# A change to a kernel

A Trainium2 kernel in Tile. Each change is traced through the code before it is run; then its result is given, and at the end why.

## The inputs

From the reference program:

~~~python
D_MODEL = 2048
BATCH = 1
SEQ = 512
DEPTH = 1
D_MIX = D_MODEL
ATTN_WIDTH = D_MIX // 2
CONV_WIDTH = D_MIX - ATTN_WIDTH
HEAD_DIM = 128
N_ATTN_HEADS = ATTN_WIDTH // HEAD_DIM
CONV_KERNEL = 31
Q_BLOCK = 128
RMS_EPS = 1e-6
LN_EPS = 1e-5
IN_SPLITS = [ATTN_WIDTH, 2 * ATTN_WIDTH, 3 * ATTN_WIDTH, 4 * ATTN_WIDTH,
             4 * ATTN_WIDTH + CONV_WIDTH, 4 * ATTN_WIDTH + 2 * CONV_WIDTH]
D_IN = 4 * ATTN_WIDTH + 3 * CONV_WIDTH
kernel_name = "hybrid_stickbreak_conformer_layer"
_drawn_inputs = setup_inputs
def setup_inputs(seed: int = 0) -> dict:
    key = jax.random.key(seed)
    ks = jax.random.split(key, 11)
    x = jax.random.normal(ks[0], (BATCH, SEQ, D_MODEL), jnp.float32)
    g_pre = 1.0 + 0.02 * jax.random.normal(ks[1], (D_MODEL,), jnp.float32)
    w_in = jax.random.normal(ks[2], (D_MODEL, D_IN), jnp.float32) * D_MODEL ** -0.5
    conv_w = jax.random.normal(ks[3], (CONV_KERNEL, 1, CONV_WIDTH), jnp.float32) * CONV_KERNEL ** -0.5
    conv_b = 0.02 * jax.random.normal(ks[4], (CONV_WIDTH,), jnp.float32)
    ln_g = 1.0 + 0.02 * jax.random.normal(ks[5], (CONV_WIDTH,), jnp.float32)
    ln_b = 0.02 * jax.random.normal(ks[6], (CONV_WIDTH,), jnp.float32)
    w_pw2 = jax.random.normal(ks[7], (CONV_WIDTH, CONV_WIDTH), jnp.float32) * CONV_WIDTH ** -0.5
    b_pw2 = 0.02 * jax.random.normal(ks[8], (CONV_WIDTH,), jnp.float32)
    w_out = jax.random.normal(ks[9], (D_MIX, D_MODEL), jnp.float32) * D_MIX ** -0.5
    g_post = 1.0 + 0.02 * jax.random.normal(ks[10], (D_MODEL,), jnp.float32)
    return {"x": x, "g_pre": g_pre, "w_in": w_in, "conv_w": conv_w, "conv_b": conv_b,
            "ln_g": ln_g, "ln_b": ln_b, "w_pw2": w_pw2, "b_pw2": b_pw2,
            "w_out": w_out, "g_post": g_post}
def setup_inputs(seed=0):
    import zlib
    import numpy as np
    out = dict(_drawn_inputs(seed))
    spreads = {}
    factors = {'conv_b': 2.804, 'ln_g': 4.752, 'ln_b': 5.604, 'b_pw2': 3.722, 'g_post': 4.055}
    for name, (base, spread) in spreads.items():
        noise = np.random.default_rng([zlib.crc32(name.encode()), seed]).standard_normal(out[name].shape)
        drawn = base * np.exp(spread * noise) if base else spread * noise
        out[name] = __import__('jax').numpy.asarray(drawn.astype(out[name].dtype))
    for name, factor in factors.items():
        out[name] = (out[name] * factor).astype(out[name].dtype)
    return out
~~~

## The kernel

This version passes the check below.

~~~python
import math
from collections import deque
from contextlib import ExitStack, nullcontext
from functools import partial
import concourse.bass as bass
import concourse.tile as tile
from concourse import mybir
from concourse._compat import with_exitstack
from concourse.masks import make_identity
F32 = mybir.dt.float32
F32R = mybir.dt.float32r
AF = mybir.ActivationFunctionType
ALU = mybir.AluOpType
P = 128
S = 512
D = 2048
KT = D // P
NT = S // P
WID = 1024
CT = WID // P
NH = 8
TAPS = 31
RMS_EPS = 1e-6
LN_EPS = 1e-5
QK_SCALE = 1.0 / math.sqrt(128.0)
LN_EXP = "natural_log_exp_and_others"
C_Q, C_K, C_V, C_ZA, C_U, C_G, C_ZC = (i * WID for i in range(7))
Z_OFF = {3: 0, 2: 512, 0: 896, 1: 1024}
A_OFF = {0: 0, 1: 512, 3: 896, 2: 1024}
ZW = 1280
SOFTMAX_TICKS, SPLIT_TICKS = 4, 2
LATER = 300
SUMS_FROM = 8
@with_exitstack
def hybrid_layer(
    ctx: ExitStack,
    tc: tile.TileContext,
    x: bass.AP,
    g_pre: bass.AP,
    w_in: bass.AP,
    conv_w: bass.AP,
    conv_b: bass.AP,
    ln_g: bass.AP,
    ln_b: bass.AP,
    w_pw2: bass.AP,
    b_pw2: bass.AP,
    w_out: bass.AP,
    g_post: bass.AP,
    out: bass.AP,
):
    nc = tc.nc
    xf = x.flatten_outer_dims()
    of = out.flatten_outer_dims()
    const = ctx.enter_context(tc.tile_pool(name="const", bufs=1))
    act8 = ctx.enter_context(tc.tile_pool(name="act8", bufs=8))
    raws = ctx.enter_context(tc.tile_pool(name="raws", bufs=2))
    his = ctx.enter_context(tc.tile_pool(name="his", bufs=2))
    los = ctx.enter_context(tc.tile_pool(name="los", bufs=2))
    t2p = ctx.enter_context(tc.tile_pool(name="t2p", bufs=32))
    small = ctx.enter_context(tc.tile_pool(name="small", bufs=4))
    dram = ctx.enter_context(tc.tile_pool(name="dram", bufs=1, space=bass.MemoryType.DRAM))
    mmp = ctx.enter_context(tc.tile_pool(name="mmp", bufs=4, space=bass.MemoryType.PSUM))
    start = ExitStack()
    trp = start.enter_context(tc.tile_pool(name="trp", bufs=4, space=bass.MemoryType.PSUM))
    early = start.enter_context(tc.tile_pool(name="early", bufs=1))
    att = ExitStack()
    def t2(name, dt=F32):
        return t2p.tile([P, S], dt, tag="t2", name=name)
    def late(name, dt=F32):
        return late_pool.tile([P, S], dt, tag="late", name=name)
    def mm(name):
        return mmp.tile([P, S], F32, tag="mm", name=name)
    def f32(ap):
        return ap.bitcast(F32)
    def split(hi, lo, src, scale=None):
        if scale is None:
            nc.scalar.activation(hi, src, AF.Copy)
            nc.vector.tensor_tensor(out=lo, in0=src, in1=f32(hi), op=ALU.subtract)
        else:
            nc.scalar.activation(hi, src, AF.Copy, scale=scale)
            nc.vector.scalar_tensor_tensor(
                out=lo, in0=src, scalar=scale, in1=f32(hi), op0=ALU.mult, op1=ALU.subtract
            )
    def rsqrt_table(y, v):
        nc.scalar.activation(y, v, AF.Ln)
        nc.scalar.activation(y, y, AF.Exp, scale=-0.5)
    def rsqrt_step(y, v, t):
        if v.shape[1] == 1:
            nc.vector.scalar_tensor_tensor(
                out=t, in0=y, scalar=v, in1=y, op0=ALU.mult, op1=ALU.mult
            )
        else:
            nc.vector.tensor_tensor(out=t, in0=y, in1=y, op=ALU.mult)
            nc.vector.tensor_tensor(out=t, in0=t, in1=v, op=ALU.mult)
        nc.vector.tensor_scalar(out=t, in0=t, scalar1=-0.5, scalar2=1.5, op0=ALU.mult, op1=ALU.add)
        nc.vector.tensor_tensor(out=y, in0=y, in1=t, op=ALU.mult)
    def rsqrt(y, v, t):
        rsqrt_table(y, v)
        rsqrt_step(y, v, t)
    nc.scalar.preload_act_table_set(LN_EXP)
    ident = const.tile([P, P], F32, name="ident")
    make_identity(nc, ident)
    pick = const.tile([4, 4, P], F32R, name="pick")
    for j in range(4):
        nc.gpsimd.tensor_copy(pick[:, j, :], ident[:4, j : j + 1].to_broadcast([4, P]))
    mean_f = const.tile([P, 1], F32, name="mean_f")
    nc.gpsimd.memset(mean_f, 1.0 / WID)
    mean_w = const.tile([P, P], F32R, name="mean_w")
    nc.gpsimd.tensor_copy(mean_w, mean_f.to_broadcast([P, P]))
    xts = []
    def load_x(m):
        tiles = [t2(f"x{m}_{j}") for j in range(4)]
        for j in range(4):
            nc.sync.dma_start(tiles[j], xf[m * P : (m + 1) * P, j * S : (j + 1) * S])
        xts.append(tiles)
    h_hi = [act8.tile([P, 4, S], F32R, tag="act", name=f"h_hi{j}") for j in range(4)]
    h_lo = [act8.tile([P, 4, S], F32R, tag="act", name=f"h_lo{j}") for j in range(4)]
    g_rows = early.tile([4, S], F32, name="g_rows")
    nc.sync.dma_start(g_rows, g_pre.rearrange("(j c) -> j c", j=4))
    load_x(0)
    g_bc = []
    def broadcast_g():
        g_hi, g_lo = (
            early.tile([4, S], F32R, name=f"g_{part}") for part in ("hi", "lo")
        )
        split(g_hi, g_lo, g_rows)
        copies = []
        for j in range(4):
            g_bc.append(t2(f"g_bc{j}"))
            ps = trp.tile([P, S], F32, tag="tr", name=f"g_ps{j}")
            nc.tensor.matmul(ps, pick[:, j, :], g_hi, start=True, stop=False)
            nc.tensor.matmul(ps, pick[:, j, :], g_lo, start=False, stop=True)
            copies.append(lambda j=j, ps=ps: nc.vector.tensor_copy(g_bc[j], ps))
        return copies
    NV = TAPS + 4
    V_CB, V_LG, V_LB, V_PB = TAPS, TAPS + 1, TAPS + 2, TAPS + 3
    vec = const.tile([P, CT, NV], F32, name="vec")
    rows = early.tile([NV, WID], F32, name="rows")
    def load_vectors():
        nc.sync.dma_start(rows[0:TAPS, :], conv_w.rearrange("k o c -> (k o) c"))
        for i, src in ((V_CB, conv_b), (V_LG, ln_g), (V_LB, ln_b), (V_PB, b_pw2)):
            nc.sync.dma_start(rows[i : i + 1, :], src[None, :])
    def turn_vectors():
        ps = trp.tile([P, S], F32, tag="tr", name="vec_ps")
        for c in range(CT):
            nc.tensor.transpose(
                ps[:, c * NV : (c + 1) * NV], rows[:, c * P : (c + 1) * P], ident[:NV, :NV],
            )
        nc.vector.tensor_copy(
            vec, ps[:, : CT * NV].rearrange("p (c v) -> p c v", v=NV)
        )
    sums = [small.tile([P, 4], F32, tag="ss", name=f"ss{m}") for m in range(NT)]
    def square(m, j):
        junk = early.tile([P, S], F32, tag="junk", bufs=2, name=f"junk{m}_{j}")
        nc.scalar.activation(junk, xts[m][j], AF.Square, accum_out=sums[m][:, j : j + 1])
    roots = {}
    def root_table(m):
        v = small.tile([P, 1], F32, tag="v", name=f"v{m}")
        y = small.tile([P, 1], F32, tag="y", name=f"y{m}")
        nc.vector.reduce_sum(out=v, in_=sums[m], axis=mybir.AxisListType.X)
        nc.vector.tensor_scalar(
            out=v, in0=v, scalar1=1.0 / D, scalar2=RMS_EPS, op0=ALU.mult, op1=ALU.add
        )
        rsqrt_table(y, v)
        roots[m] = y, v
    def root(m):
        y, v = roots[m]
        rsqrt_step(y, v, small.tile([P, 1], F32, tag="t", name=f"t{m}"))
        return y
    def scale_x(m, j, y):
        xt = xts[m][j]
        nc.vector.scalar_tensor_tensor(
            out=xt, in0=xt, scalar=y, in1=g_bc[j], op0=ALU.mult, op1=ALU.mult
        )
    def turn_x(m, j):
        ps = trp.tile([P, S], F32, tag="tr", name=f"xT{m}_{j}")
        for i in range(4):
            cs = slice(i * P, (i + 1) * P)
            nc.tensor.transpose(ps[:, cs], xts[m][j][:, cs], ident)
        src = ps.rearrange("p (i t) -> p i t", i=4)
        ms = slice(m * P, (m + 1) * P)
        hi, lo = h_hi[j][:, :, ms], h_lo[j][:, :, ms]
        nc.scalar.activation(hi, src, AF.Copy)
        return lambda: nc.vector.tensor_tensor(out=lo, in0=src, in1=f32(hi), op=ALU.subtract)
    floor = [0]
    def stream(src, kn, name, ahead=2000):
        ahead = min(ahead, tc.cur_priority - floor[0])
        with tc.high_priority(offset=ahead) if ahead > 0 else nullcontext():
            raw, hi, lo = fetch(src, kn, name)
            split(hi, lo, raw)
        return hi, lo
    def fetch(src, kn, name):
        n = src.shape[1]
        raw = raws.tile([P, kn, n], F32, tag="raw", name=f"r_{name}")
        hi = his.tile([P, kn, n], F32R, tag="hi", name=f"h_{name}")
        lo = los.tile([P, kn, n], F32R, tag="lo", name=f"l_{name}")
        nc.sync.dma_start(raw, src.rearrange("(k p) c -> p k c", p=P))
        return raw, hi, lo
    steps = []
    latest = [None]
    class Step:
        def __init__(self, load, units):
            self.load, self.units = load, units
    def mm3(ps, w, a, first, last):
        (wh, wl), (ah, al) = w, a
        nc.tensor.matmul(ps, wh, ah, start=first, stop=False)
        nc.tensor.matmul(ps, wh, al, start=False, stop=False)
        latest[0] = nc.tensor.matmul(ps, wl, ah, start=False, stop=last).ins
    def h_at(k, lo=0, hi=S):
        return h_hi[k // 4][:, k % 4, lo:hi], h_lo[k // 4][:, k % 4, lo:hi]
    def pair(c0, post, name):
        ps = {}
        def unit(half, i):
            def go(w):
                hi, lo = w
                if half == 0:
                    ps[i] = mm(f"{name}_{i}")
                cs = slice(i * P, (i + 1) * P)
                for k in range(8):
                    mm3(
                        ps[i], (hi[:, k, cs], lo[:, k, cs]), h_at(half * 8 + k),
                        half == 0 and k == 0, half == 1 and k == 7,
                    )
                if half == 1:
                    post(i, ps[i])
            return go
        for half in range(2):
            src = w_in[half * 1024 : (half + 1) * 1024, c0 : c0 + 256]
            steps.append(Step(
                lambda src=src, half=half: stream(src, 8, f"{name}{half}"),
                [unit(half, 0), unit(half, 1)],
            ))
    bgq = deque()
    sig, conv = {}, {}
    def post_g(c):
        def post(i, ps):
            sig[c + i] = t2(f"sig{c + i}")
            nc.scalar.activation(sig[c + i], ps, AF.Sigmoid)
        return post
    def post_u(c):
        def post(i, ps):
            ct = c + i
            hg = hgp.tile([P, TAPS - 1 + S], F32, tag="hg", name=f"hg{ct}")
            nc.gpsimd.memset(hg[:, : TAPS - 1], 0.0)
            nc.vector.tensor_tensor(out=hg[:, TAPS - 1 :], in0=ps, in1=sig.pop(ct), op=ALU.mult)
            acc = t2(f"acc{ct}")
            conv[ct] = acc
            bgq.append(lambda: nc.vector.tensor_scalar(
                out=acc, in0=hg[:, 0:S], scalar1=vec[:, ct, 0:1],
                scalar2=vec[:, ct, V_CB : V_CB + 1], op0=ALU.mult, op1=ALU.add,
            ))
            for j in range(1, TAPS):
                bgq.append(lambda j=j: nc.vector.scalar_tensor_tensor(
                    out=acc, in0=hg[:, j : j + S], scalar=vec[:, ct, j : j + 1], in1=acc,
                    op0=ALU.mult, op1=ALU.add,
                ))
            bgq.append(lambda: add_to_sum(ct))
        return post
    s_hi, s_lo = {}, {}
    ln_sums = {}
    def add_to_sum(c):
        if c == 1:
            ln_sums[0] = t2("ln_sum")
            nc.gpsimd.tensor_tensor(out=ln_sums[0], in0=conv[0], in1=conv[1], op=ALU.add)
        elif c > 1:
            nc.gpsimd.tensor_tensor(out=ln_sums[0], in0=ln_sums[0], in1=conv[c], op=ALU.add)
    def mean_of(src, name):
        hi, lo = late(f"{name}_hi", F32R), late(f"{name}_lo", F32R)
        split(hi, lo, src)
        ps = op2.tile([P, S], F32, tag="o2", name=f"ln_{name}")
        nc.tensor.matmul(ps, mean_w, hi, start=True, stop=False)
        nc.tensor.matmul(ps, mean_w, lo, start=False, stop=True)
        return ps
    def layer_norm():
        mu = mean_of(ln_sums[0], "mu")
        yield
        sqs = [late(f"ln_sq{c}") for c in range(CT)]
        for c in range(CT):
            nc.vector.tensor_tensor(out=conv[c], in0=conv[c], in1=mu, op=ALU.subtract)
            nc.scalar.activation(sqs[c], conv[c], AF.Square)
            if c >= 2:
                eng = nc.gpsimd if c % 2 == 0 else nc.vector
                eng.tensor_tensor(out=sqs[c % 2], in0=sqs[c % 2], in1=sqs[c], op=ALU.add)
            yield
        nc.vector.tensor_tensor(out=sqs[0], in0=sqs[0], in1=sqs[1], op=ALU.add)
        var = mean_of(sqs[0], "var")
        v, y, t = late("ln_v"), late("ln_y"), late("ln_t")
        nc.vector.tensor_scalar_add(v, var, LN_EPS)
        tc.keep_in_program_order(nc.scalar.preload_act_table_set(LN_EXP))
        rsqrt(y, v, t)
        yield
        for c in range(CT):
            nc.vector.tensor_tensor(out=conv[c], in0=conv[c], in1=y, op=ALU.mult)
            nc.scalar.activation(
                conv[c], conv[c], AF.Silu, scale=vec[:, c, V_LG : V_LG + 1],
                bias=vec[:, c, V_LB : V_LB + 1],
            )
            yield
        for c in range(CT):
            s_hi[c], s_lo[c] = late(f"s_hi{c}", F32R), t2(f"s_lo{c}", F32R)
            split(s_hi[c], s_lo[c], conv[c])
            yield
    v_hi, v_lo, q_parts, k_parts, o_raw = {}, {}, {}, {}, {}
    heads_ready, ticks = deque(), [0]
    def v_src(chunk, kg):
        return w_in[kg * S : (kg + 1) * S, C_V + chunk * S : C_V + (chunk + 1) * S]
    def v_load(chunk, kg):
        return stream(v_src(chunk, kg), 4, f"v{chunk}{kg}")
    def v_block(chunk, kg, m, ps, w):
        hi, lo = w
        for i in range(4):
            k = kg * 4 + i
            ah, al = h_at(k, m * P, (m + 1) * P)
            first, last = k == 0, k == KT - 1
            nc.tensor.matmul(ps, ah, hi[:, i, :], start=first, stop=False)
            nc.tensor.matmul(ps, ah, lo[:, i, :], start=False, stop=False)
            nc.tensor.matmul(ps, al, hi[:, i, :], start=False, stop=last)
        if kg == 3:
            a, b = t2(f"v_hi{chunk}_{m}", F32R), t2(f"v_lo{chunk}_{m}", F32R)
            v_hi[chunk, m], v_lo[chunk, m] = a, b
            split(a, b, ps)
    def values(chunk):
        ps = {}
        def unit(kg, ms):
            def go(w):
                for m in ms:
                    if kg == 0:
                        ps[m] = mm(f"v{chunk}_{m}")
                    v_block(chunk, kg, m, ps[m], w)
            return go
        for kg in range(4):
            steps.append(Step(
                lambda kg=kg: v_load(chunk, kg), [unit(kg, (0, 1)), unit(kg, (2, 3))]
            ))
    def post_q(h):
        def post(i, ps):
            a, b = t2(f"q_hi{h + i}", F32R), t2(f"q_lo{h + i}", F32R)
            q_parts[h + i] = a, b
            split(a, b, ps, scale=QK_SCALE)
        return post
    def post_k(h):
        def post(i, ps):
            a, b = t2(f"k_hi{h + i}", F32R), t2(f"k_lo{h + i}", F32R)
            k_parts[h + i] = a, b
            split(a, b, ps)
            heads_ready.append((h + i, ticks[0] + 2))
        return post
    def keep_past(t):
        for b in range(NT):
            o = Z_OFF[b] + b * P
            blk = t[:, o : o + P]
            nc.gpsimd.affine_select(
                out=blk, in_=blk, compare_op=ALU.is_gt, fill=0.0, base=0,
                pattern=[[-1, P]], channel_multiplier=1,
            )
    def attend(h):
        (qh, ql), (kh, kl) = q_parts.pop(h), k_parts.pop(h)
        chunk, hs = h // 4, slice((h % 4) * P, (h % 4 + 1) * P)
        z = zp.tile([P, 3 * S], F32, tag="z", name=f"z{h}")
        for b in (3, 2, 0, 1):
            w = (b + 1) * P
            ts = slice(b * P, (b + 1) * P)
            mm3(z[:, Z_OFF[b] : Z_OFF[b] + w], (qh[:, ts], ql[:, ts]), (kh[:, :w], kl[:, :w]),
                True, True)
        t1 = attp.tile([P, ZW], F32, tag="t1", name=f"t1_{h}")
        t3 = attp.tile([P, ZW], F32, tag="t3", name=f"t3_{h}")
        zz = z[:, :ZW]
        tc.keep_in_program_order(nc.scalar.preload_act_table_set(LN_EXP))
        nc.scalar.activation(t1, zz, AF.Abs)
        nc.scalar.activation(t1, t1, AF.Exp, scale=-1.0)
        nc.scalar.activation(t1, t1, AF.Ln, bias=1.0)
        nc.vector.scalar_tensor_tensor(
            out=t1, in0=zz, scalar=0.0, in1=t1, op0=ALU.max, op1=ALU.add
        )
        keep_past(t1)
        for b in range(NT):
            sl = slice(Z_OFF[b], Z_OFF[b] + (b + 1) * P)
            src = t1[:, sl][:, ::-1]
            nc.vector.tensor_tensor_scan(
                out=t3[:, sl][:, ::-1], data0=src, data1=src, initial=0.0,
                op0=ALU.add, op1=ALU.bypass,
            )
        nc.vector.tensor_tensor(out=t3, in0=zz, in1=t3, op=ALU.subtract)
        nc.scalar.activation(t3, t3, AF.Exp)
        keep_past(t3)
        yield
        aps = zp.tile([P, 3 * S], F32, tag="z", name=f"aT{h}")
        for sb in range(NT):
            for b in range(sb, NT):
                o = A_OFF[sb] + (b - sb) * P
                i = Z_OFF[b] + sb * P
                nc.tensor.transpose(aps[:, o : o + P], t3[:, i : i + P], ident)
        ah = attp.tile([P, ZW], F32R, tag="ah", name=f"ah{h}")
        al = attp.tile([P, ZW], F32R, tag="al", name=f"al{h}")
        split(ah, al, aps[:, :ZW])
        yield
        o_ps = op.tile([P, S], F32, tag="o", name=f"o_ps{h}")
        for sb in range(NT):
            w = (NT - sb) * P
            asl = slice(A_OFF[sb], A_OFF[sb] + w)
            mm3(o_ps[:, sb * P :], (v_hi[chunk, sb][:, hs], v_lo[chunk, sb][:, hs]),
                (ah[:, asl], al[:, asl]), sb == 0, sb == NT - 1)
        o_raw[h] = t2(f"o{h}")
        nc.scalar.copy(o_raw[h], o_ps)
        yield
    def attention():
        while True:
            while not heads_ready or ticks[0] < heads_ready[0][1]:
                yield
            h = heads_ready.popleft()[0]
            stages = attend(h)
            for wait in (SOFTMAX_TICKS, SPLIT_TICKS, 0):
                next(stages)
                for _ in range(wait):
                    yield
    def post_za(h):
        def post(i, ps):
            sz = t2(f"sz{h + i}")
            nc.scalar.activation(sz, ps, AF.Silu)
            o = o_raw[h + i]
            nc.gpsimd.tensor_tensor(out=o, in0=o, in1=sz, op=ALU.mult)
        return post
    szc = {}
    def post_zc(c):
        def post(i, ps):
            szc[c + i] = t2(f"szc{c + i}")
            nc.scalar.activation(szc[c + i], ps, AF.Silu)
        return post
    def pointwise(t):
        def unit(i):
            def go(w):
                hi, lo = w
                c = 2 * t + i
                ps = mm(f"pw{c}")
                cs = slice(i * P, (i + 1) * P)
                for k in range(CT):
                    mm3(ps, (hi[:, k, cs], lo[:, k, cs]), (s_hi[k], s_lo[k]), k == 0, k == CT - 1)
                yc = szc[c]
                nc.vector.scalar_tensor_tensor(
                    out=yc, in0=ps, scalar=vec[:, c, V_PB : V_PB + 1], in1=yc,
                    op0=ALU.add, op1=ALU.mult,
                )
            return go
        src = w_pw2[:, t * 256 : (t + 1) * 256]
        steps.append(Step(lambda: stream(src, 8, f"pw{t}"), [unit(0), unit(1)]))
    HT = S // 2
    form = {}
    partial_form = []
    def y_raw(k, half):
        t = o_raw[k] if k < CT else szc[k - CT]
        return t[:, half * HT : (half + 1) * HT]
    def make_form(q):
        hi = act8.tile([P, CT, HT], F32R, tag="act", name=f"f_hi{q}")
        lo = act8.tile([P, CT, HT], F32R, tag="act", name=f"f_lo{q}")
        form[q] = hi, lo
        tt = nc.vector.tensor_tensor
        plain = {1: (0, 0), 2: (CT, 0), 4: (CT, 1)}
        if q in plain:
            k0, half = plain[q]
            for k in range(CT):
                split(hi[:, k], lo[:, k], y_raw(k0 + k, half))
            return
        if q in (5, 7):
            partial_form[:] = [
                t2(f"form{q}_{j}").rearrange("p (i t) -> p i t", i=2) for j in range(4)
            ]
        for k in range(CT):
            f = partial_form[k // 2][:, k % 2]
            if q == 5:
                tt(out=f, in0=y_raw(k, 1), in1=y_raw(CT + k, 1), op=ALU.subtract)
            elif q == 6:
                tt(out=f, in0=f, in1=y_raw(k, 0), op=ALU.subtract)
            elif q == 3:
                tt(out=f, in0=f, in1=y_raw(CT + k, 0), op=ALU.add)
            else:
                tt(out=f, in0=y_raw(k, 0), in1=y_raw(k, 1), op=ALU.subtract)
            if k % 2:
                j = k // 2
                split(hi[:, k - 1 : k + 1], lo[:, k - 1 : k + 1], partial_form[j])
    yg, xr, gp = {}, {}, {}
    ssy = const.tile([P, NT, 4], F32, name="ssy")
    def load_final():
        for e in range(4):
            gp[e] = fin.tile([P, S], F32, tag="gp", bufs=4, name=f"gp{e}")
            nc.sync.dma_start(gp[e], g_post[e * S : (e + 1) * S].partition_broadcast(P))
    def load_residual(m):
        xr[m] = act8.tile([P, 4, S], F32, tag="act", name=f"xr{m}")
        nc.sync.dma_start(xr[m], xf[m * P : (m + 1) * P, :].rearrange("t (e c) -> t e c", e=4))
    SUMS = ((5, (0, 0), (0, 1)), (6, 5, (1, 1)), (4, 6, (1, 0)), (7, (0, 1), (1, 1)))
    PLAIN = {1: (0, 0), 3: (1, 1), 2: (1, 0)}
    ORDER = (1, 5, 6, 3, 2, 7, 4)
    w_sum = {}
    sumq = deque()
    def w_block(r, c, p, kg):
        rows = slice((r * 2 + kg) * S, (r * 2 + kg + 1) * S)
        cols = slice((2 * p + c) * S, (2 * p + c + 1) * S)
        return w_out[rows, cols].rearrange("(k p) c -> p k c", p=P)
    def plan_sums():
        for q, base, more in SUMS:
            for accumulate in (False, True):
                for p in range(2):
                    for kg in range(2):
                        def go(q=q, base=base, more=more, accumulate=accumulate, p=p, kg=kg):
                            if accumulate:
                                return nc.gpsimd.dma_start(
                                    w_sum[q, p, kg], w_block(*more, p, kg), accum_op=ALU.add
                                )
                            w_sum[q, p, kg] = dram.tile([P, 4, S], F32, name=f"ws{q}{p}{kg}")
                            return nc.gpsimd.dma_start(
                                w_sum[q, p, kg],
                                w_sum[base, p, kg] if isinstance(base, int)
                                else w_block(*base, p, kg),
                            )
                        sumq.append(go)
    plan_sums()
    turn = [0]
    def parts(name):
        turn[0] += 1
        if turn[0] % 3 == 0:
            return (
                fin.tile([P, 4, S], F32R, tag="hi", bufs=1, name=f"h_{name}"),
                fin.tile([P, 4, S], F32R, tag="lo", bufs=1, name=f"l_{name}"),
            )
        return (
            his.tile([P, 4, S], F32R, tag="hi", name=f"h_{name}"),
            los.tile([P, 4, S], F32R, tag="lo", name=f"l_{name}"),
        )
    def load_w(q, p, kg):
        name = f"w{q}{p}{kg}"
        n = ORDER.index(q)
        if (p, kg) == (1, 0) and n + 1 < len(ORDER):
            make_form(ORDER[n + 1])
        ahead = min(2000, tc.cur_priority - floor[0])
        with tc.high_priority(offset=ahead):
            raw = raws.tile([P, 4, S], F32, tag="raw", name=f"r_{name}")
            nc.sync.dma_start(raw, w_block(*PLAIN[q], p, kg) if q in PLAIN else w_sum[q, p, kg])
            hi, lo = parts(name)
            split(hi, lo, raw)
        return hi, lo
    banks = {}
    def keep(tag, m, e, name):
        yg[m, e] = t2(f"{name}{m}_{e}")
        return yg[m, e]
    def square_sum(m, e, src):
        junk = fin.tile([P, S], F32, tag="junk", bufs=1, name=f"jy{m}_{e}")
        nc.scalar.activation(junk, src, AF.Square, accum_out=ssy[:, m, e : e + 1])
    def product_done(q, p, i):
        m1, m2 = i, 2 + i
        a, b = banks.get(("a", p, i)), banks.get(("b", p, i))
        tt = nc.vector.tensor_tensor
        if q == 1:
            nc.scalar.copy(keep("s1", m1, 2 * p, "s1_"), a)
        elif q == 5:
            nc.scalar.copy(keep("t5", m2, 2 * p + 1, "t5_"), b)
        elif q == 6:
            nc.scalar.copy(keep("r", m1, 2 * p + 1, "r_"), a)
        elif q == 3:
            c12 = yg[m1, 2 * p + 1]
            tt(out=c12, in0=b, in1=c12, op=ALU.subtract)
            done(m1, 2 * p + 1)
        elif q == 2:
            c11 = yg[m1, 2 * p]
            tt(out=c11, in0=banks["c", p, i], in1=c11, op=ALU.add)
            done(m1, 2 * p)
        elif q == 7:
            c22 = yg[m2, 2 * p + 1]
            tt(out=c22, in0=c22, in1=a, op=ALU.subtract)
            done(m2, 2 * p + 1)
        else:
            e = 2 * p
            c21 = keep("c21", m2, e, "c21_")
            square_sum(m2, e, a)
            scaled = partial(nc.vector.tensor_tensor, out=c21, in0=a, in1=gp[e], op=ALU.mult)
            if p == 0:
                scaled()
                sum_most(m2)
                finish(m1, 2, lambda: None)
            else:
                with tc.manual_schedule(engines={mybir.EngineType.DVE}):
                    finish(m2, 2, scaled)
            return
        if q == 2 and p == 1:
            sum_most(m1)
    def done(m, e):
        square_sum(m, e, yg[m, e])
        nc.vector.tensor_tensor(out=yg[m, e], in0=yg[m, e], in1=gp[e], op=ALU.mult)
    def bank(q, p, i):
        which = {1: "a", 6: "a", 7: "a", 4: "a", 5: "b", 3: "b", 2: "c"}[q]
        if q in (1, 2, 5):
            pool, tag = (mmp, "mm") if q == 1 else (op2, "o2")
            banks[which, p, i] = pool.tile([P, S], F32, tag=tag, name=f"{which}{p}{i}")
        return banks[which, p, i]
    def product(q):
        first, last = q in (1, 2, 5), q in (4, 2, 3)
        def run(w, p, kg, i):
            if kg == 0:
                bank(q, p, i)
            ps = bank_of(q, p, i)
            hi, lo = w
            fh, fl = form[q]
            for k in range(4):
                kk = kg * 4 + k
                ts = slice(i * P, (i + 1) * P)
                st, en = first and kk == 0, kk == CT - 1
                nc.tensor.matmul(ps, fh[:, kk, ts], hi[:, k, :], start=st, stop=False, skip_group_check=True)
                nc.tensor.matmul(ps, fh[:, kk, ts], lo[:, k, :], start=False, stop=False, skip_group_check=True)
                nc.tensor.matmul(ps, fl[:, kk, ts], hi[:, k, :], start=False, stop=en, skip_group_check=True)
            if kg == 1:
                product_done(q, p, i)
            elif q == ORDER[0] and (p, i) == (0, 0):
                tc.keep_in_program_order(nc.scalar.preload_act_table_set(LN_EXP))
        def bank_of(q, p, i):
            which = {1: "a", 6: "a", 7: "a", 4: "a", 5: "b", 3: "b", 2: "c"}[q]
            return banks[which, p, i]
        held = []
        for p in range(2):
            for kg in range(2):
                if q == 4 and p == 1:
                    if kg == 0:
                        units = [lambda w: held.append(w)]
                    else:
                        def half(i):
                            def go(w):
                                run(held[0], 1, 0, i)
                                run(w, 1, 1, i)
                            return go
                        units = [half(0), half(1)]
                else:
                    units = [
                        lambda w, p=p, kg=kg, i=i: run(w, p, kg, i) for i in range(2)
                    ]
                if q == 4 and (p, kg) in ((0, 0), (0, 1)):
                    rest = units[1]
                    units[1] = lambda w, rest=rest, kg=kg: (rest(w), load_residual(2 * kg), load_residual(2 * kg + 1))
                steps.append(Step(lambda q=q, p=p, kg=kg: load_w(q, p, kg), units))
    most = {}
    def sum_most(m):
        v = const.tile([P, 1], F32, name=f"fv{m}")
        nc.vector.tensor_tensor(out=v, in0=ssy[:, m, 0:1], in1=ssy[:, m, 1:2], op=ALU.add)
        nc.vector.tensor_tensor(out=v, in0=v, in1=ssy[:, m, 3:4], op=ALU.add)
        nc.vector.tensor_scalar(
            out=v, in0=v, scalar1=1.0 / D, scalar2=RMS_EPS, op0=ALU.mult, op1=ALU.add
        )
        most[m] = v
    def finish(m, left, scaled):
        v = most[m]
        y = small.tile([P, 1], F32, tag="y", name=f"fy{m}")
        t = small.tile([P, 1], F32, tag="t", name=f"ft{m}")
        nc.vector.scalar_tensor_tensor(
            out=v, in0=ssy[:, m, left : left + 1], scalar=1.0 / D, in1=v, op0=ALU.mult, op1=ALU.add
        )
        scaled()
        rsqrt(y, v, t)
        for e in range(4):
            o = xr[m][:, e, :]
            if e == 1 or e == 3 and m < 3:
                nc.scalar.mul(yg[m, e], yg[m, e], y)
                nc.gpsimd.tensor_tensor(out=o, in0=yg[m, e], in1=o, op=ALU.add)
            else:
                nc.vector.scalar_tensor_tensor(
                    out=o, in0=yg[m, e], scalar=y, in1=o, op0=ALU.mult, op1=ALU.add
                )
            nc.sync.dma_start(of[m * P : (m + 1) * P, e * S : (e + 1) * S], o)
    def heads(t):
        pair(C_Q + t * 256, post_q(2 * t), f"q{t}")
        pair(C_K + t * 256, post_k(2 * t), f"k{t}")
    def gates_a(t):
        pair(C_ZA + t * 256, post_za(2 * t), f"za{t}")
    def gates_c(t):
        pair(C_ZC + t * 256, post_zc(2 * t), f"zc{t}")
    def conv_in(t):
        pair(C_G + t * 256, post_g(2 * t), f"g{t}")
        pair(C_U + t * 256, post_u(2 * t), f"u{t}")
    conv_in(0)
    heads(0)
    conv_in(1)
    heads(1)
    values(1)
    conv_in(2)
    heads(2)
    conv_in(3)
    heads(3)
    gates_a(0)
    gates_a(1)
    gates_c(0)
    gates_a(2)
    n_norm = len(steps)
    gates_c(1)
    gates_c(2)
    gates_c(3)
    gates_a(3)
    n_in = len(steps)
    for t in range(4):
        pointwise(t)
    n_pw = len(steps)
    for q in ORDER:
        product(q)
    ctx.enter_context(tc.manual_schedule(engines={mybir.EngineType.PE}))
    ps0 = [mm(f"v0_{m}") for m in range(NT)]
    with tc.manual_schedule(engines={mybir.EngineType.DVE, mybir.EngineType.Activation}):
        copies = broadcast_g()
        w0 = [fetch(v_src(0, 0), 4, "v00")]
        load_x(1)
        w0.append(fetch(v_src(0, 1), 4, "v01"))
        load_x(2)
        load_x(3)
        load_vectors()
        floor[0] = tc.cur_priority
        def part(kg, i):
            raw, hi, lo = w0[kg]
            split(hi[:, i], lo[:, i], raw[:, i])
        def x_tile(m, y, *between):
            scale_x(m, 0, y)
            scale_x(m, 1, y)
            for j in range(4):
                for f in between:
                    f(j)
                lo = turn_x(m, j)
                if j + 2 < 4:
                    scale_x(m, j + 2, y)
                lo()
        def go(kg, m):
            v_block(0, kg, m, ps0[m], w0[kg][1:])
        def ahead(m):
            def at(j):
                if j < 2:
                    square(m, 2 * j)
                    square(m, 2 * j + 1)
                elif j == 2:
                    root_table(m)
                else:
                    root(m)
            return at
        for j in range(4):
            square(0, j)
        for c in copies[:3]:
            c()
        root_table(0)
        x_tile(0, root(0), lambda j: part(0, j), lambda j: copies[3]() if j == 0 else None)
        go(0, 0)
        for j in range(4):
            part(1, j)
            square(1, j)
        root_table(1)
        go(1, 0)
        root(1)
        for m in range(1, NT):
            between = [ahead(m + 1)] if m + 1 < NT else []
            x_tile(m, roots[m][0], *between, lambda j: go(0, m) if j == 3 else None)
            go(1, m)
    raw, *w = fetch(v_src(0, 2), 4, "v02")
    for i in range(4):
        split(w[0][:, i], w[1][:, i], raw[:, i])
    for kg in (2, 3):
        if kg == 3:
            w = v_load(0, kg)
        for m in range(NT):
            v_block(0, kg, m, ps0[m], w)
    turn_vectors()
    start.close()
    zp = att.enter_context(tc.tile_pool(name="zp", bufs=1, space=bass.MemoryType.PSUM))
    op = att.enter_context(tc.tile_pool(name="op", bufs=1, space=bass.MemoryType.PSUM))
    attp = att.enter_context(tc.tile_pool(name="attp", bufs=1))
    hgp = att.enter_context(tc.tile_pool(name="hgp", bufs=2))
    heads_run = attention()
    def background(count, later):
        for _ in range(count):
            if bgq:
                tc.cur_priority += later
                bgq.popleft()()
                tc.cur_priority -= later
    loaded = {0: steps[0].load()}
    for n, step in enumerate(steps):
        if n == n_norm:
            att.close()
            op2 = ctx.enter_context(
                tc.tile_pool(name="op2", bufs=4, space=bass.MemoryType.PSUM)
            )
            late_stack = ExitStack()
            late_pool = late_stack.enter_context(tc.tile_pool(name="late", bufs=11))
            ln = layer_norm()
            bgq.extend([lambda: next(ln, None)] * (3 * CT + 3))
        if n == n_pw - 1:
            make_form(ORDER[0])
        if n == n_pw:
            late_stack.close()
            fin = ctx.enter_context(tc.tile_pool(name="fin", bufs=1))
            load_final()
        if n >= SUMS_FROM and sumq:
            tc.add_manual_dep(
                sumq.popleft()().ins, latest[0].name,
                mybir.DependencyInfo(mybir.DependencyClass.Sync, mybir.DependencyReason.DATA),
                reason="not before its step",
            )
        if n + 1 < len(steps):
            loaded[n + 1] = steps[n + 1].load()
        w = loaded.pop(n)
        for unit in step.units:
            unit(w)
            if n < n_norm:
                ticks[0] += 1
                next(heads_run)
                background(4, LATER)
            else:
                background(2, 0)
_INS = ["x", "g_pre", "w_in", "conv_w", "conv_b", "ln_g", "ln_b", "w_pw2", "b_pw2", "w_out", "g_post"]
_OUTS = [((1, 512, 2048), "float32")]
def kernel(**inputs):
    import numpy as _np
    import concourse.bacc as _bacc
    import concourse.tile as _tile
    from concourse import mybir as _mybir
    from concourse.bass_utils import run_bass_kernel_spmd as _run
    nc = _bacc.Bacc("TRN2", target_bir_lowering=False, num_devices=1)
    arrays, args = {}, []
    for name in _INS:
        a = _np.ascontiguousarray(inputs[name])
        arrays[f"in_{name}_dram"] = a
        args.append(nc.dram_tensor(f"in_{name}_dram", a.shape, _mybir.dt.from_np(a.dtype), kind="ExternalInput").ap())
    for i, (shape, dtype) in enumerate(_OUTS):
        dt = _mybir.dt.from_np(_np.dtype(dtype))
        args.append(nc.dram_tensor(f"out_{i}_dram", shape, dt, kind="ExternalOutput").ap())
    with _tile.TileContext(nc) as tc:
        hybrid_layer(tc, *args)
    r = _run(nc, [arrays], core_ids=[0])
    got = tuple(r.results[0][f"out_{i}_dram"] for i in range(len(_OUTS)))
    return got[0]
~~~

## The check

Each version is built for the chip and then run in the instruction-level simulator with its race detector on. The run must end, and the outputs must be finite and agree with the reference within bounds. A version can fail by a data race, a semaphore race, a deadlock, NaN or inf, wrong values, a read of memory that it has not written, or a refusal by the build. The simulator fills memory that was never written with NaN and refuses most reads of bytes that still belong to an earlier tile. Tile gives a tile its slot at its first write; tiles of one tag take their slots in the order in which the code first writes them, while other ready work may be reordered; a deadlock over slots is found when the kernel is built. The race detector takes semaphore waits and drains, with what follows from them, as order. Queue order serves between TensorE's matmuls and transposes, except in the row-tile case below; on another engine it does not order a compute instruction's write after an earlier compute instruction's read, whatever the distance. It also counts as data races, when nothing orders them, two engines on one PSUM bank and 32-partition quadrant, reads included; two matmuls from different row tiles of one tiling mode into one bank and quadrant; and two Pool instructions in which different Q7 cores both read or both write the same 16 partitions, the cores being counted from each operand's start partition. A wait on an engine's compute instruction covers its earlier compute instructions. Most reads of SBUF or PSUM bytes last written under another tensor's name are refused, padding included.

## Change 1, to the kernel above

~~~diff
--- before.py
+++ after.py
@@ -100,38 +100,21 @@
     nc.scalar.preload_act_table_set(LN_EXP)
     ident = const.tile([P, P], F32, name="ident")
     make_identity(nc, ident)
-    pick = const.tile([4, 4, P], F32R, name="pick")
-    for j in range(4):
-        nc.gpsimd.tensor_copy(pick[:, j, :], ident[:4, j : j + 1].to_broadcast([4, P]))
     mean_f = const.tile([P, 1], F32, name="mean_f")
     nc.gpsimd.memset(mean_f, 1.0 / WID)
     mean_w = const.tile([P, P], F32R, name="mean_w")
     nc.gpsimd.tensor_copy(mean_w, mean_f.to_broadcast([P, P]))
-    xts = []
-    def load_x(m):
-        tiles = [t2(f"x{m}_{j}") for j in range(4)]
-        for j in range(4):
-            nc.sync.dma_start(tiles[j], xf[m * P : (m + 1) * P, j * S : (j + 1) * S])
-        xts.append(tiles)
+    xts = [[t2(f"x{m}_{j}") for j in range(4)] for m in range(NT)]
+    def load_x(m, j):
+        nc.sync.dma_start(xts[m][j], xf[m * P : (m + 1) * P, j * S : (j + 1) * S])
     h_hi = [act8.tile([P, 4, S], F32R, tag="act", name=f"h_hi{j}") for j in range(4)]
     h_lo = [act8.tile([P, 4, S], F32R, tag="act", name=f"h_lo{j}") for j in range(4)]
-    g_rows = early.tile([4, S], F32, name="g_rows")
-    nc.sync.dma_start(g_rows, g_pre.rearrange("(j c) -> j c", j=4))
-    load_x(0)
-    g_bc = []
-    def broadcast_g():
-        g_hi, g_lo = (
-            early.tile([4, S], F32R, name=f"g_{part}") for part in ("hi", "lo")
-        )
-        split(g_hi, g_lo, g_rows)
-        copies = []
-        for j in range(4):
-            g_bc.append(t2(f"g_bc{j}"))
-            ps = trp.tile([P, S], F32, tag="tr", name=f"g_ps{j}")
-            nc.tensor.matmul(ps, pick[:, j, :], g_hi, start=True, stop=False)
-            nc.tensor.matmul(ps, pick[:, j, :], g_lo, start=False, stop=True)
-            copies.append(lambda j=j, ps=ps: nc.vector.tensor_copy(g_bc[j], ps))
-        return copies
+    g_rows = early.tile([KT, P], F32, name="g_rows")
+    g_col = const.tile([P, KT], F32, name="g_col")
+    def turn_g():
+        ps = trp.tile([P, S], F32, tag="tr", name="g_ps")
+        nc.tensor.transpose(ps[:, :KT], g_rows, ident[:KT, :KT])
+        nc.vector.tensor_copy(g_col, ps[:, :KT])
     NV = TAPS + 4
     V_CB, V_LG, V_LB, V_PB = TAPS, TAPS + 1, TAPS + 2, TAPS + 3
     vec = const.tile([P, CT, NV], F32, name="vec")
@@ -150,9 +133,16 @@
             vec, ps[:, : CT * NV].rearrange("p (c v) -> p c v", v=NV)
         )
     sums = [small.tile([P, 4], F32, tag="ss", name=f"ss{m}") for m in range(NT)]
-    def square(m, j):
-        junk = early.tile([P, S], F32, tag="junk", bufs=2, name=f"junk{m}_{j}")
-        nc.scalar.activation(junk, xts[m][j], AF.Square, accum_out=sums[m][:, j : j + 1])
+    def square(m, j, eng=None):
+        junk = t2(f"junk{m}_{j}")
+        total = sums[m][:, j : j + 1]
+        if eng is None:
+            nc.scalar.activation(junk, xts[m][j], AF.Square, accum_out=total)
+        else:
+            eng.tensor_tensor_reduce(
+                out=junk, in0=xts[m][j], in1=xts[m][j], scale=1.0, scalar=0.0,
+                op0=ALU.mult, op1=ALU.add, accum_out=total,
+            )
     roots = {}
     def root_table(m):
         v = small.tile([P, 1], F32, tag="v", name=f"v{m}")
@@ -167,21 +157,37 @@
         y, v = roots[m]
         rsqrt_step(y, v, small.tile([P, 1], F32, tag="t", name=f"t{m}"))
         return y
-    def scale_x(m, j, y):
-        xt = xts[m][j]
-        nc.vector.scalar_tensor_tensor(
-            out=xt, in0=xt, scalar=y, in1=g_bc[j], op0=ALU.mult, op1=ALU.mult
-        )
+    whole = {}
     def turn_x(m, j):
         ps = trp.tile([P, S], F32, tag="tr", name=f"xT{m}_{j}")
         for i in range(4):
             cs = slice(i * P, (i + 1) * P)
             nc.tensor.transpose(ps[:, cs], xts[m][j][:, cs], ident)
+        if m == 0:
+            whole[j] = early.tile([P, 4, S], F32, tag="whole", bufs=3, name=f"xw{j}")
         src = ps.rearrange("p (i t) -> p i t", i=4)
         ms = slice(m * P, (m + 1) * P)
         hi, lo = h_hi[j][:, :, ms], h_lo[j][:, :, ms]
         nc.scalar.activation(hi, src, AF.Copy)
-        return lambda: nc.vector.tensor_tensor(out=lo, in0=src, in1=f32(hi), op=ALU.subtract)
+        return (
+            lambda: nc.vector.tensor_tensor(out=lo, in0=src, in1=f32(hi), op=ALU.subtract),
+            lambda: nc.scalar.copy(whole[j][:, :, ms], src),
+        )
+    rbc = []
+    def broadcast_roots():
+        ps = trp.tile([P, S], F32, tag="tr", name="r_ps")
+        for m in range(NT):
+            wide = t2(f"rw{m}")[:, :P]
+            nc.vector.tensor_copy(wide, roots[m][0].to_broadcast([P, P]))
+            nc.tensor.transpose(ps[:, m * P : (m + 1) * P], wide, ident)
+        rbc.append(t2("rbc"))
+        nc.scalar.copy(rbc[0], ps)
+    def norm(k):
+        x = whole[k // 4][:, k % 4, :]
+        nc.vector.scalar_tensor_tensor(
+            out=x, in0=x, scalar=g_col[:, k : k + 1], in1=rbc[0], op0=ALU.mult, op1=ALU.mult
+        )
+        split(h_hi[k // 4][:, k % 4, :], h_lo[k // 4][:, k % 4, :], x)
     floor = [0]
     def stream(src, kn, name, ahead=2000):
         ahead = min(ahead, tc.cur_priority - floor[0])
@@ -318,7 +324,7 @@
         if kg == 3:
             a, b = t2(f"v_hi{chunk}_{m}", F32R), t2(f"v_lo{chunk}_{m}", F32R)
             v_hi[chunk, m], v_lo[chunk, m] = a, b
-            split(a, b, ps)
+            split(a, b, ps, scale=roots[m][0] if chunk == 0 else None)
     def values(chunk):
         ps = {}
         def unit(kg, ms):
@@ -698,64 +704,78 @@
     ctx.enter_context(tc.manual_schedule(engines={mybir.EngineType.PE}))
     ps0 = [mm(f"v0_{m}") for m in range(NT)]
     with tc.manual_schedule(engines={mybir.EngineType.DVE, mybir.EngineType.Activation}):
-        copies = broadcast_g()
-        w0 = [fetch(v_src(0, 0), 4, "v00")]
-        load_x(1)
-        w0.append(fetch(v_src(0, 1), 4, "v01"))
-        load_x(2)
-        load_x(3)
-        load_vectors()
-        floor[0] = tc.cur_priority
+        w0 = {}
+        def load_w0(kg, eng=nc.sync):
+            raw, hi, lo = (
+                raws.tile([P, 4, S], F32, tag="raw", name=f"r_v0{kg}"),
+                his.tile([P, 4, S], F32R, tag="hi", name=f"h_v0{kg}"),
+                los.tile([P, 4, S], F32R, tag="lo", name=f"l_v0{kg}"),
+            )
+            w0[kg] = raw, hi, lo
+            if kg == 0:
+                for i in range(4):
+                    eng.dma_start(raw[:, i], v_src(0, 0)[i * P : (i + 1) * P, :])
+            else:
+                eng.dma_start(raw, v_src(0, kg).rearrange("(k p) c -> p k c", p=P))
         def part(kg, i):
             raw, hi, lo = w0[kg]
-            split(hi[:, i], lo[:, i], raw[:, i])
-        def x_tile(m, y, *between):
-            scale_x(m, 0, y)
-            scale_x(m, 1, y)
-            for j in range(4):
-                for f in between:
-                    f(j)
-                lo = turn_x(m, j)
-                if j + 2 < 4:
-                    scale_x(m, j + 2, y)
-                lo()
-        def go(kg, m):
+            k = kg * 4 + i
+            split(hi[:, i], lo[:, i], raw[:, i], g_col[:, k : k + 1])
+        nc.sync.dma_start(g_rows, g_pre.rearrange("(k p) -> k p", p=P))
+        load_x(0, 0)
+        load_w0(0, nc.scalar)
+        for m in range(1, NT):
+            load_x(m, 0)
+        for m in range(NT):
+            load_x(m, 1)
+        load_w0(1)
+        for m in range(NT):
+            load_x(m, 2)
+        for m in range(NT):
+            load_x(m, 3)
+        floor[0] = tc.cur_priority
+        turn_g()
+        blocks = [(kg, m) for kg in range(4) for m in range(NT)]
+        squares = {}
+        for n, (j, m) in enumerate((j, m) for j in range(4) for m in range(NT)):
+            squares.setdefault(n // 2, []).append((m, j, nc.vector if n % 2 else None))
+        def turn_block(n):
+            if n < len(blocks):
+                kg, m = blocks[n]
+                return turn_x(m, kg)
+            return ()
+        for f in turn_block(0):
+            f()
+        for i in range(4):
+            part(0, i)
+        for f in turn_block(1):
+            f()
+        normed = 0
+        for n, (kg, m) in enumerate(blocks):
+            rest = turn_block(n + 2)
             v_block(0, kg, m, ps0[m], w0[kg][1:])
-        def ahead(m):
-            def at(j):
-                if j < 2:
-                    square(m, 2 * j)
-                    square(m, 2 * j + 1)
-                elif j == 2:
-                    root_table(m)
-                else:
-                    root(m)
-            return at
-        for j in range(4):
-            square(0, j)
-        for c in copies[:3]:
-            c()
-        root_table(0)
-        x_tile(0, root(0), lambda j: part(0, j), lambda j: copies[3]() if j == 0 else None)
-        go(0, 0)
-        for j in range(4):
-            part(1, j)
-            square(1, j)
-        root_table(1)
-        go(1, 0)
-        root(1)
-        for m in range(1, NT):
-            between = [ahead(m + 1)] if m + 1 < NT else []
-            x_tile(m, roots[m][0], *between, lambda j: go(0, m) if j == 3 else None)
-            go(1, m)
-    raw, *w = fetch(v_src(0, 2), 4, "v02")
-    for i in range(4):
-        split(w[0][:, i], w[1][:, i], raw[:, i])
-    for kg in (2, 3):
-        if kg == 3:
-            w = v_load(0, kg)
-        for m in range(NT):
-            v_block(0, kg, m, ps0[m], w)
+            for f in rest:
+                f()
+            if kg < 3:
+                if m == 0 and kg > 0:
+                    load_w0(kg + 1)
+                part(kg + 1, m)
+            for sq in squares.get(n, ()):
+                square(*sq)
+            if n == 8:
+                for other in range(NT):
+                    root_table(other)
+                for other in range(NT):
+                    root(other)
+                broadcast_roots()
+            if n > 8:
+                for _ in range(1 + (n >= 13)):
+                    norm(normed)
+                    normed += 1
+        while normed < KT:
+            norm(normed)
+            normed += 1
+    load_vectors()
     turn_vectors()
     start.close()
     zp = att.enter_context(tc.tile_pool(name="zp", bufs=1, space=bass.MemoryType.PSUM))
~~~

### Trace

1. Hunks in order.
- `pick` is removed. `load_x` becomes per (m, j), with sixteen `x` tiles named up front under tag `t2`.
- `g_rows` becomes [16,128] and a `const` tile `g_col` [128,16] is added. `broadcast_g` is replaced by `turn_g`, with one `tr` PSUM tile.
- `square` takes its junk from `t2` and gains a DVE form.
- `scale_x` is gone. `turn_x` creates `whole[j]` (pool `early`, tag `whole`, `bufs=3`) and returns two closures. `broadcast_roots` and `norm` are new.
- `v_block` splits chunk 0 with `scale=roots[m][0]`.
- The opening is rewritten: four `w0` loads, sixteen blocks, interleaved squares, roots and norms. `load_vectors` moves after them.

2. `turn_g`. The operand `g_rows` [16,128] with identity `ident[:KT, :KT]` gives [128,16] in `ps[:, :KT]`. `g_rows` is written by `nc.sync.dma_start(g_rows, g_pre.rearrange("(k p) -> k p", p=P))`, so `g_col[p, k]` = g[128k+p]. That is the row index of weight k-tile k. `part` passes `g_col[:, k : k + 1]` as the scale with k = kg*4+i, which matches. The DVE instruction reads PSUM once and writes SBUF, which is legal.

3. Arithmetic. For chunk 0 the value is sum over d of x·(g·w), then times the per-token root. In `v_block` the output partitions are tokens of block m, so `roots[m][0]` [128,1] is the right per-partition scalar. Before n = 9 `h_hi` holds raw x. Does `norm(k)` overwrite raw x that a later block needs? `norm(0)` comes at n=9 and writes h_hi[0], last read at n=3. `norm(4)` and `norm(5)` come at n=13, with h_hi[1] last read at n=7. `norm(8)` comes at n=15, with h_hi[2] last read at n=11. h_hi[3] is normed after the loop. The values hold.

4. `broadcast_roots`. `wide[p, c] = y[p]`, and its transpose gives `ps[p, c] = y[c]` for each token column. `rbc` is a full [128,512] tile, written wholly by `nc.scalar.copy(rbc[0], ps)`. `root(other)` has run for all four m before it. `norm` multiplies by g per channel partition and root per token column, which is right.

5. Squares. The enumeration puts n = 0..15 into `squares[0..7]`, two each, so all sixteen run by n=7 and every column of `sums` is written before `root_table` at n=8. Junk tiles are released at once. `t2` holds 16 x tiles plus junk, and 32 slots suffice: with 16 x and 16 junk, then `rw0`..`rw3` and `rbc`, those five need slots of early x tiles. Tile x0_0 is last read by its square and its turn, both in the first trips, so it frees without `rw0`. The sync queue loads x in the order (0,0),(1,0).., and all sixteen slots are free at the start. No cycle there.

6. Weight buffers, `raws`, `his` and `los` at two each. `load_w0(2)` comes at n=4 after `v_block(0, 1, 0, ...)`. It reuses the slot of w0[0], whose raw was read by `part(0, 0..3)` before the loop and whose hi and lo were last read at n=3. `load_w0(3)` at n=8 reuses w0[1], last read at n=7. `part(2,0)` follows on ACT and needs only PE work already issued. Closed.

7. PSUM `tr`, four slots. The order is g_ps, xT blocks 0, 1, 2 and so on, with r_ps after block 10. Each xT is freed by the two ACT reads and one DVE read made in the same trip. The PE turn for n+2 waits only on tiles from earlier trips. PSUM totals `mm` 4 plus `tr` 4 = 8 banks. Fine.

8. Space. The total is close, so it is added in bytes.
- act8: 8*8192 = 65536.
- raws, his, los: 6*8192 = 49152.
- t2: 32*2048 = 65536.
- const: ident 512, mean_f 32, mean_w 512, vec 1120, g_col 64, ssy 64, four fv 128, giving 2432.
- small: four tags of four 32-byte slots, 512.
- early: g_rows 512, rows 4096, whole 3*8192 = 24576, giving 29184.
- Sum: 212352, against about 212,800. It fits by about 450 bytes. A fourth `whole` slot would not have.

9. `whole`, three slots for four tiles. When are they first written? `whole[j]` is made for block (kg=j, m=0), index 4j, and turned at n = 4j-2 by `turn_block(n + 2)`. So whole[0] comes before the loop, whole[1] at n=2, whole[2] at n=6 and whole[3] at n=10. The first write is `lambda: nc.scalar.copy(whole[j][:, :, ms], src)`, run by `for f in rest: f()`. At n=10 whole[3] needs a slot, and the oldest is whole[0]. Its readers are `norm(0)`..`norm(3)`, since `x = whole[k // 4][:, k % 4, :]`.

10. Trips of `if n > 8`: n=9 does norm(0), n=10 norm(1), n=11 norm(2), n=12 norm(3). At n=10 the order is turn, v_block, closures, part (kg=2, so part(3,2)), then norm(1). So the ACT copy into whole[3] precedes norm(1), norm(2) and norm(3). Could the scheduler move it later? The block stands under `tc.manual_schedule(engines={mybir.EngineType.DVE, mybir.EngineType.Activation})`, so ACT keeps code order. Each norm ends in `split(h_hi..., x)`, whose first instruction is `nc.scalar.activation(hi, src, AF.Copy)`, reading whole[0] on ACT. That read stands behind the copy on the same queue. The copy waits for whole[0]'s release, and the release waits for the ACT read in norm(3) at n=12.

11. Could another slot serve? whole[1] is released after norm(7) at n=14 and whole[2] after norm(11) past the loop, both later still. The cycle is closed on every schedule and lies over slots, so the build finds it.

12. Remaining places. `load_vectors` writes `rows` before `turn_vectors` and before `start.close()`. The DVE `tensor_tensor_reduce` takes two SBUF inputs in one quadrant; the Trainium skill does not say more of that builder. `early` is closed after all norms are issued.

13. Weighing: the arithmetic, the weight slots and the space (by about 450 bytes) hold. The fourth `whole` tile wants a slot two trips before its holder can be let go, within one fixed ACT order. The forecast is a deadlock reported when the kernel is scheduled. A space or operand refusal is the lesser alternative.

Verdict before the run: it deadlocks (chance of passing: 5 in 100).

### Result

The version deadlocked.

~~~text
DeadlockException: Deadlock detected!
Tile xw3_519 (needed by I-534, InstTensorCopy from kernel.py::174) is waiting for a slot of tag 'whole' of pool 'early' (bufs=3); all of that tag's slots are held by xw0_174, xw1_251, xw2_360.
Tile r_u00_776 (needed by I-779, InstDMACopy from kernel.py::203) is waiting for a slot of tag 'raw' of pool 'raws' (bufs=2); all of that tag's slots are held by r_g01_720, r_v03_428.
Tile h_g01_721 (needed by I-724, InstActivation from kernel.py::77) is waiting for a slot of tag 'hi' of pool 'his' (bufs=2); all of that tag's slots are held by h_g00_715, h_v03_429.
If the tiles on a line above must be live at the same time, raise bufs= for their tag or give some of them another tag.
  line 843, in kernel: with _tile.TileContext(nc) as tc:
~~~

## Trying a fix

Steps 9 to 11 found it: xw3_519 (I-534) is the n=10 copy, xw0_174 waits for norm(3) at n=12, and the raw and hi lines follow. norm(0)..norm(3) must precede that copy; at n=9 rbc exists, and a fourth 8192-byte slot would not fit.

~~~diff
--- before.py
+++ after.py
@@ -770,5 +770,5 @@
                 broadcast_roots()
             if n > 8:
-                for _ in range(1 + (n >= 13)):
+                for _ in range(4 if n == 9 else 1 + (n >= 13)):
                     norm(normed)
                     normed += 1
~~~

At n=9 the four readers of whole[0] now stand before the n=10 copy on ACT. norm(8) comes at n=13, after h_hi[2]'s last read at n=11, and norm(12) at n=15 follows v_block(3, 3), so raw x survives. No space is added. The remaining risk is the new DVE tensor_tensor_reduce, which a finished run has not shown yet; passing remains likelier. Chance of passing: 80 in 100.

The patched version passed the check.

The run confirms that issuing norm(0) to norm(3) at n=9 cures the deadlock for the check. It was not run on a chip, and the run does not prove each remaining hunk alone. Three slots and the fixed order stay. Given up is one norm a trip: four now stand before the n=10 work on ACT and DVE. Another order, which was not run, would issue the copies of blocks 12, 13 and 14 into `whole[3]` only after norm(3). Holding back block 12's copy alone would not do, since block 13's copy at n=11 would then be the first write.

## Why change 1 failed

A tile that takes a used slot must have its first write issued after every use of the slot's holder that stands on the same engine, where that engine is kept in code order. This follows from Tile's slot at first write and from `manual_schedule`, which names Activation. Before the change no `whole` tiles existed: x was scaled in place in its `t2` tile, and the eight `act8` slots held the eight `h_hi` and `h_lo` tiles.

On a chip. The build stops while the instructions are being ordered, so no program exists and nothing reaches a chip.

The trace in hindsight. The forecast was right, by the reported cause. Steps 9 to 11 decided it, and they hold.

One step is false. Step 5 says "those five need slots of early x tiles". The sixteen x tiles leave 16 of the 32 slots, and junk tiles give theirs back once their square is done, so `rw0` to `rw3` and `rbc` need no x slot.

Step 8's sum, 212352 of about 212,800 bytes, recounts correctly. Step 12 left `tensor_tensor_reduce` open; the patched version passes with it, which settles it for this check only.

To carry over. When a change rotates fewer slots than tiles and fixes an engine's order, list the trip of each tile's first write and of every use, on each engine, of the tile whose slot it takes. A use on the first write's engine must be issued earlier, and a use on another engine must not wait for anything that stands behind that write.
